# A change to a kernel

A Trainium2 kernel in raw Bass. Each change is traced through the code before it is run; then its result is given, and at the end why.

## The inputs

From the reference program:

~~~python
D_MODEL = 1024
BATCH = 1
SEQ = 256
DEPTH = 2
EPS = 1e-6
M_HEADS = 4
M_DH = D_MODEL // 8
M_W = M_HEADS * M_DH
M_CHUNK = 128
CONV_K = 4
B_HEADS = 8
B_DH = D_MODEL // 16
B_W = B_HEADS * B_DH
MOBA_BLOCK = 256
MOBA_TOPK = 3
MOBA_QCHUNK = 64
C_HEADS = 8
C_DH = D_MODEL // 16
C_VDH = 2 * C_DH
C_W = C_HEADS * C_VDH
C_QBLOCK = 128
PEER_HEADS = 8
PEER_NKEYS = 128
PEER_N = PEER_NKEYS * PEER_NKEYS
PEER_DK = 256
PEER_TOPK = 16
PEER_TOK_CHUNK = 128
IN_EVEN = 4 * M_W + 2 * M_HEADS + 3 * B_W
MIX_EVEN = M_W + B_W
IN_ODD = 4 * C_HEADS * C_DH + C_HEADS * C_VDH
N_EVEN = (DEPTH + 1) // 2
N_ODD = DEPTH // 2
DEPTH_2 = 1
HEAD_DIM = 64
MEM_LEN = 256
GRID_W = 64
NA_HEADS = D_MODEL // (2 * HEAD_DIM)
NA_WIN_ROWS = 8
NA_WIN_COLS = 16
DIL_PAIRS = ((128, 1), (512, 4), (2048, 16))
DIL_GROUPS = len(DIL_PAIRS)
DIL_HEADS_PER_GROUP = D_MODEL // (4 * HEAD_DIM)
DIL_HEADS = DIL_GROUPS * DIL_HEADS_PER_GROUP
DIL_BLOCK = 128
MEM_HEADS = 4
T5_BUCKETS = 32
T5_MAX_DIST = 1024
def setup_inputs(seed=0):
    out = dict(first_inputs(seed))
    for name, value in second_inputs(seed + 1).items():
        if name != "x":
            out[name + "_2"] = value
    return out
def setup_inputs(seed=0):
    import zlib
    import numpy as np
    out = dict(_drawn_inputs(seed))
    spreads = {}
    factors = {'norm_mix_g': 2.987,
     'ev_igate_b': 8.0,
     'ev_mnorm_g': 2.896,
     'ev_qn_g': 3.937,
     'ev_kn_g': 5.23,
     'od_qn_g': 4.071,
     'od_kn_g': 3.066,
     'g_mix_2': 2.908,
     'qk_gain_2': 3.791,
     't5_table_2': 3.173,
     'g_mem_2': 8.0,
     'b_r1_2': 50.44,
     'b_r2_2': 27.112,
     'od_onorm_g': 3.363,
     'na_rpb_2': 5.596,
     'g_ffn_2': 8.0}
    for name, (base, spread) in spreads.items():
        noise = np.random.default_rng([zlib.crc32(name.encode()), seed]).standard_normal(out[name].shape)
        drawn = base * np.exp(spread * noise) if base else spread * noise
        out[name] = jnp.asarray(drawn.astype(out[name].dtype))
    for name, factor in factors.items():
        out[name] = (out[name] * factor).astype(out[name].dtype)
    return out
~~~

## The kernel

This version passes the check below. Parts that the changes do not touch are left out, as marked.

~~~python
import math
from contextlib import ExitStack
import numpy as np
import concourse.bass as bass
from concourse import mybir
F32 = mybir.dt.float32
U32 = mybir.dt.uint32
ALU = mybir.AluOpType
ACT = mybir.ActivationFunctionType
AX = mybir.AxisListType
P = 128
D = 1024
S = 256
T = S // P
KT = D // P
EPS = 1e-6
NEG = -1e30
RING = 4
CH = 512
# ... lines 20 to 35 left out
N_EXP, N_GRP, PER_GRP = 32, 4, 8
ROW_HOMES = (4, 5, 6, 7, 2, 3, 0, 1)
MOE_RING = 6
AHEAD = 8
QUAD = 4
QUADS = N_EXP // QUAD
CAP = P // QUAD
FULL = CAP
PIECES = 12
# ... lines 45 to 84 left out
def weight_stream():
# ... lines 86 to 88 left out
    for n in (2, 3, 0, 1):
        slots.append(("ada", view("ada_w", 0, n * CH), [("part", n), ("quarters", n)]))
    vecs = [("vec", view("ada_w", l, n * CH), [("sum" if l == 0 or n >= 10 else "row", l, n)])
# ... lines 92 to 116 left out
    rows("out0", ("ev_w_out", 0), CH, ("y", CH))
    vec(4)
    for n in range(4):
        slots.append(("wq0", view("peer_wq", 0, n * CH), [("tile0", 0, 4 * n)]))
# ... lines 121 to 131 left out
    for n in range(2):
        rows("out2", ("w_out_2", 0), n * CH, ("y", n * CH))
# ... lines 134 to 137 left out
def attention_segments(stage, v):
# ... lines 139 to 142 left out
    def unit(chunk, base, parts):
        u = len(units)
        units.append(dict(chunk=chunk, base=base, n=len(parts), first=len(segs)))
        for i, (qt, kt, b, bias, val) in enumerate(parts):
            segs.append(dict(u=u, i=i, q=qt[b:b + 64, :], k=kt[b:b + 64, :], bias=bias, v=val, first=i == 0,
                             last=i == len(parts) - 1, keys=(P, S) if bias[0] == "alibi" else (S, S)))
# ... lines 149 to 173 left out
def program(nc, a, out):
    ctx = ExitStack()
    with ctx:
        ctx.enter_context(nc.allow_non_contiguous_dma(reason="small parameter columns"))
        def sb(name, shape, dt=F32):
            return ctx.enter_context(nc.sbuf_tensor(name, shape, dt))
        def sem(name):
            return ctx.enter_context(nc.semaphore(name))
        x = sb("x", [P, T, D])
        h = sb("h", [P, T, D])
        y_g2 = sb("y_g2", [P, 4 * D])
        y = y_g2[:, 0:T * D].rearrange("p (t n) -> p t n", t=T)
        g2 = y_g2[:, T * D:4 * D].rearrange("p (l n) -> p l n", l=2)
        hT = sb("hT", [P, KT, S])
        mod = sb("mod", [P, 5 * D])
        arena = sb("arena", [P, 32768])
        ring = arena[:, 0:RING * KT * CH].rearrange("p (r n) -> p r n", r=RING)
# ... lines 191 to 193 left out
        gvec = sb("gvec", [P, D])
        cst = sb("cst", [P, C_ALL])
        ada_b = sb("ada_b", [24, CH])
# ... lines 197 to 202 left out
        ada_rows = sb("ada_rows", [P, 3, CH])
# ... lines 204 to 215 left out
        ada_part = [work[:, 0:CH], work[:, CH:2 * CH]]
# ... lines 217 to 243 left out
        sp_ = ctx.enter_context(nc.psum_tensor("scores", [P, 2, 512], F32))
        tp = ctx.enter_context(nc.psum_tensor("turned", [P, 2, 512], F32))
# ... lines 246 to 361 left out
        p_in = [sem(f"p_in{i}") for i in range(AHEAD)]
        p_used = sem("p_used")
# ... lines 364 to 368 left out
        out_done = sem("out_done")
# ... lines 370 to 376 left out
        selt_moved = sem("selt_moved")
# ... lines 378 to 382 left out
        down_moved = sem("down_moved")
        scat_done = sem("scat_done")
        scat_read = sem("scat_read")
# ... lines 386 to 390 left out
        turns_of = dict(ada=(2, 0, 3, 1), vec=(2, 3), lead=(0, 1), last=(2, 3, 1, 0))
        place, before, use, taken, held = [], [], [], {}, [0] * RING
        for n, (name, _, _) in enumerate(slots):
            kind = name if name in ("ada", "vec") else "last" if name in ("in2", "out2") else "lead"
# ... lines 395 to 443 left out
        CONVS = 6
        flat_h = h[:, :, :].rearrange("p t n -> p (t n)")
        flat_y = y_g2[:, 0:T * D]
        weighed_w = [flat_y[:, CH * (i - 16):CH * (i - 15)] if i in (16, 17) else flat_h[:, CH * (i % 4):CH * (i % 4 + 1)] for i in range(VECS)]
        logits = {"moba": [work[:, CH * i:CH * (i + 1)] for i in range(4)],
                  "block2": [work[:, 0:3 * CH], flat_h[:, 0:3 * CH]]}
        turned_p = {"moba": [y[:, t, CH:2 * CH] for t in range(T)],
                    "block2": [work[:, 3 * CH:4 * CH], flat_h[:, 3 * CH:4 * CH]]}
        def logit(stage_name, sg, j, t):
# ... lines 453 to 455 left out
            c0 = CH * (j % 6 % 3)
            return slots_[j % 6 // 3][:, c0 + t * S:c0 + (t + 1) * S]
        def unit_logits(stage_name, u, t=None):
# ... lines 459 to 463 left out
            c0 = CH * (j % 6 % 3)
            both = buf[:, c0:c0 + un["n"] * CH].rearrange("p (g t n) -> p t g n", t=T, n=S)
            return both if t is None else both[:, t]
        def score_bank(j):
            return (sp_, gp)[j // 2 % 2][:, j % 2, :]
# ... lines 469 to 475 left out
        def norm_bank(stage_name, b):
            return op[:, 1, :] if stage_name == "moba" else (sp_[:, 0, :], sp_[:, 1, :], op[:, 0, :])[b]
# ... lines 478 to 518 left out
        t5_tab = flat_y[0:T5_BUCKETS, 3 * CH:3 * CH + 12]
        na_pad = tk[0:NA_HEADS * NDR, 5888:5888 + RW]
        moe_slot = [ring[:, place[len(slots) - RING + i], :] for i in range(RING)] + [zbuf[:, 0:4096], tk[:, 0:4096], arena[:, 28672:32768], y_g2[:, :]]
# ... lines 522 to 528 left out
        picked_in = zbuf[:, 6720:6784].rearrange("p (t n) -> p t n", t=T)
        w_in = zbuf[:, 7064:7128].rearrange("p (t n) -> p t n", t=T)
        picked = zbuf[:, 6800:6864].rearrange("p (t n) -> p t n", t=T)
        rank = zbuf[:, 6864:6928].rearrange("p (t n) -> p t n", t=T)
        w_over = zbuf[:, 6928:6992].rearrange("p (t n) -> p t n", t=T)
        below = zbuf[:, 6992:7056].rearrange("p (t n) -> p t n", t=T)
        over = zbuf[:, 7056:7058]
        flag = zbuf[:, 7058:7059].bitcast(U32)
        all_ones = gvec[:, 0:P]
        earlier = gvec[:, P:2 * P]
        xe = mod[:, 0:1024].rearrange("p (k n) -> p k n", k=KT)
        eout = mod[:, 1024:2048]
        selT = mod[:, 2048:2304].rearrange("p (t n) -> p t n", t=T)
        sel = mod[:, 2304:2560].rearrange("p (t n) -> p t n", t=T)
        selg = mod[:, 2560:2816].rearrange("p (t n) -> p t n", t=T)
# ... lines 544 to 549 stand in the diff
        def spill_src(j, e):
            v = w_e[j].rearrange("e (k p) n -> p e k n", p=P)
            if isinstance(e, int):
                return v[:, e, :, :]
            return v[:, bass.ds(e, 1), :, :].rearrange("p o k n -> p (o k) n")
        def piece_place(q, n):
            if isinstance(q, int) and q == 0 and n < AHEAD:
                return n
            return (n + PIECES - AHEAD) % MOE_RING
        def piece_landed(q, n):
            if isinstance(q, int) and q == 0 and n < AHEAD:
                return 16
            if piece_place(q, n) < 4:
                return q * 32 + (32 if n >= AHEAD else 16)
            return q * 32 + (16 if n >= MOE_RING else 0)
        def piece_src(q, n):
            if isinstance(q, int):
# ... lines 567 to 569 left out
        def _(sync):
# ... lines 571 to 597 left out
            def first_piece(n):
                sync.dma_start(moe_slot[n], piece_src(0, n)).then_inc(p_in[n], 16)
            def next_piece(q, n):
                r = piece_place(q, n)
                sync.dma_start(moe_slot[r], piece_src(q, n)).then_inc(p_in[r], 16)
# ... lines 603 to 606 left out
            sync.wait_ge(y_ready, 2)
            for n in range(RING, MOE_RING + 1):
                first_piece(n)
            sync.wait_ge(gemm_done, g_n)
            for n in range(2, RING):
                first_piece(n)
            sync.wait_ge(x_ready, 5 * T)
            first_piece(MOE_RING + 1)
            for n in range(AHEAD, PIECES):
                sync.wait_ge(p_used, n - AHEAD + 1)
                next_piece(0, n)
            for n in range(PIECES):
                sync.wait_ge(p_used, PIECES + n - (AHEAD if n < AHEAD - MOE_RING else MOE_RING) + 1)
                next_piece(1, n)
            with sync.Fori(2, QUADS) as q:
# ... lines 622 to 631 stand in the diff
                for s in range(MOE_RING):
                    e, j = divmod(s, 3)
                    sync.dma_start(spill_view(s, j), spill_src(j, e)).then_inc(p_in[s], 16)
                with sync.Fori(1, N_EXP // 2) as i:
                    for s in range(MOE_RING):
                        e, j = divmod(s, 3)
                        if j < 2:
                            sync.wait_ge(e_up, i * 8 + (4 * e + 2 * j + 2 - 8))
                        else:
                            sync.wait_ge(e_down, i * 8 + (4 * e + 4 - 8))
                        sync.dma_start(spill_view(s, j), spill_src(j, i * 2 + e)).then_inc(p_in[s], 16)
                sync.wait_ge(x_ready, 6 * T)
                sync.wait_ge(out_done, 16 * 2 * T)
                sync.dma_start(out[0].rearrange("(t p) n -> p t n", p=P), x[:]).then_inc(out_done, 16)
                sync.wait_ge(out_done, 16 * (2 * T + 1))
            sync.wait_ge(out_done, 16 * 2 * T)
        @block.gpsimd
        def _(pool):
# ... lines 650 to 654 left out
            def load_gain(n, src):
                if n >= 1:
                    pool.wait_ge(gvec_used, T * n)
                row = bass.AP(tensor=src.tensor, offset=src.offset, ap=[[0, P], [1, D]])
                pool.dma_start(gvec[:], row).then_inc(gvec_in, 16)
            def divide_rows(stage_name):
                units, segs = att[stage_name]
                u0 = unit_base[stage_name]
                for i, sg in enumerate(segs):
# ... lines 664 to 667 left out
                    if sg["keys"][0] == S:
                        c0 = CH * (i % 6 % 3)
                        rows = logits[stage_name][i % 6 // 3][:, c0:c0 + CH].rearrange("p (t n) -> p t n", t=T)
# ... lines 671 to 734 left out
        def _(pe):
            def project(name, part=slice(None), tile=None):
# ... lines 737 to 795 left out
            def turn_rows(rows, halves=2):
                for b in range(halves):
# ... lines 798 to 800 left out
                    for c in range(4):
                        k = 4 * b + c
                        mm = pe.transpose(tp[:, n % 2, c * P:(c + 1) * P], rows[:, k * P:(k + 1) * P], ident)
# ... lines 804 to 816 left out
            def head_spread(stage_name, i):
# ... lines 818 to 822 left out
                for half in range(2):
                    r = 32 * j + 16 * half
                    mm = pe.matmul(tp[64 * half:64 * (half + 1), i % 2, :], ident[:, r:r + 1].to_broadcast([P, 64]),
                                   norm_scale(b), start=True, stop=True)
                mm.then_inc(qk_spread, 1)
            def project_and_norm():
# ... lines 829 to 831 left out
                for m, tile, sums, spreads in steps:
                    project("in2", slice(m, m + 1), tile=tile)
# ... lines 834 to 837 left out
            def attention(stage_name):
# ... lines 839 to 850 left out
                def turn_weights(i):
# ... lines 852 to 855 left out
                    for c in range(T):
                        for t in range(T):
                            if c * P < sg["keys"][t]:
                                mm = pe.transpose(tp[:, i % 2, c * S + t * P:c * S + (t + 1) * P],
                                                  logit(stage_name, sg, i, t)[:, c * P:(c + 1) * P], ident)
                    mm.then_inc(t_done, 1)
                def sum_values(i):
# ... lines 863 to 867 left out
                    for c in range(T):
                        q0 = 0 if c * P < sg["keys"][0] else P
                        rows, c0 = sg["v"]
                        mm = pe.matmul(op[un["base"]:un["base"] + 64, sg["u"] // 2 % 2, q0:S], rows[:, c, c0:c0 + 64],
                                       turned_p[stage_name][i % 2][:, c * S + q0:(c + 1) * S],
                                       start=sg["first"] and c == 0, stop=sg["last"] and c == T - 1, skip_group_check=True)
# ... lines 874 to 883 left out
            def gates():
                for k in range(KT):
                    for part in range(2):
                        mm = pe.matmul(sp_[32 * part:32 * part + 4, part, 0:S], gate_w[:, k, 4 * part:4 * part + 4], hT[:, k, :],
                                       start=k == 0, stop=k == KT - 1)
                mm.then_inc(gates_mm, 1)
            def gate_columns():
# ... lines 891 to 893 left out
                for c, row in enumerate((G_, EM_)):
                    for t in range(T):
                        mm = pe.transpose(tp[:, 0, 4 * (2 * c + t):4 * (2 * c + t) + 4], row[:, t * P:(t + 1) * P], ident[0:4, 0:4])
                mm.then_inc(gates_t, 1)
            def mlstm():
                pe.wait_ge(silu_done, 8)
                pe.wait_ge(gates_c, 1)
                def scores(hh):
# ... lines 902 to 905 left out
                    pe.matmul(tp[:, hh % 2, 0:S], ident[0:4, hh:hh + 1].to_broadcast([4, P]), NM_,
                              start=True, stop=True).then_inc(mm_b, 1)
                    pe.matmul(sp_[:, hh % 2, 0:S], k[:, 0:P], q, start=True, stop=True)
                    pe.matmul(sp_[:, hh % 2, S:S + P], k[:, P:S], q[:, P:S], start=True, stop=True).then_inc(mm_s, 1)
# ... lines 910 to 927 left out
            def turn_keys(l):
# ... lines 929 to 932 left out
                for c in range(2):
                    mm = pe.transpose(sp_[:, 1, c * P:(c + 1) * P], keys[:, c, :], ident)
                mm.then_inc(keys_t, 1)
                pe.wait_ge(keys_m, l + 1)
            def score_first(m):
# ... lines 938 to 940 left out
                for c in range(4):
                    mm = pe.matmul(sp_[:, n % 2, c * P:(c + 1) * P], zt(4 * m + c)[:, 0:P], keysT[:, c % 2, :],
                                   start=True, stop=True)
                mm.then_inc(sub_done, 1)
            def score_part(l, t, head):
# ... lines 946 to 948 left out
                for c in range(2):
                    mm = pe.matmul(sp_[:, n % 2, c * P:(c + 1) * P], zt1[:, head % 2, c, :], keysT[:, c, :], start=True, stop=True)
                mm.then_inc(sub_done, 1)
            summed = [0]
            def sum_row(n):
# ... lines 954 to 956 left out
                for b in range(2):
                    mm = pe.matmul(op[:, b, :], diag[:, n % DIAGS, :], rowbuf[n % ROWS][:, D + b * 512:D + (b + 1) * 512],
# ... lines 959 to 971 left out
            def spread_columns():
                pe.wait_ge(ada_moved, 6)
                for m in range(4):
                    r = 32 * m
                    bank = (gp, tp)[m // 2][:, m % 2, :]
# ... lines 977 to 997 left out
            def turn_tile(src, t):
                for b in range(2):
                    for c in range(4):
                        k = 4 * b + c
                        mm = pe.transpose(tp[:, b, c * P:(c + 1) * P], src[:, t, k * P:(k + 1) * P], ident)
                    mm.then_inc(d_turned, 1)
            def part(t, p):
# ... lines 1005 to 1007 left out
                tok = slice(P, S) if t else slice(0, P)
# ... lines 1009 to 1020 left out
            def sum_squares(t, j):
                pe.wait_ge(d_sq, 4 * t + j + 1)
                pe.matmul(sp_[32 * j:32 * (j + 1), 0, :], blk[:, 48:80], soft[j % 2], start=True, stop=True).then_inc(d_sqsum, 1)
            def spread_roots(t, j):
# ... lines 1025 to 1027 left out
                for half in range(2):
                    r = 32 * j + 16 * half
                    mm = pe.matmul(tp[64 * half:64 * (half + 1), j % 2, :], ident[:, r:r + 1].to_broadcast([P, 64]), root64,
                                   start=True, stop=True)
                mm.then_inc(d_sqspread, 1)
            def head_scores(t, hh):
# ... lines 1034 to 1037 left out
                for c in range(2):
                    mm = pe.matmul(sp_[:, c, hh % 2 * S:hh % 2 * S + nk], zq[64 * c:64 * (c + 1), hh, :], zk[64 * c:64 * (c + 1), hh, 0:nk],
                                   start=True, stop=True)
                mm.then_inc(a_scored, 1)
            def head_turn(t, hh):
# ... lines 1043 to 1046 left out
                for c in range(2):
                    for u in range(t + 1):
                        i = c * (t + 1) + u
                        mm = pe.transpose(tp[:, hh % 2, i * P:(i + 1) * P], soft[n % 3][:, c * S + u * P:c * S + (u + 1) * P], ident)
# ... lines 1051 to 1135 left out
            for m in range(7):
                project("in0", slice(m, m + 1))
                if m == 0:
                    pe.wait_ge(t5_in, 16 * (NA_HEADS + 3))
                    for g in range(DIL_GROUPS):
                        mm = pe.matmul((tp if g < 2 else op)[0:DIL_HPG, g % 2, 0:TW], t5_tab[:, g * DIL_HPG:(g + 1) * DIL_HPG], t5_hot,
# ... lines 1142 to 1146 left out
                if m:
                    project("vec", slice(2 * m - 2, 2 * m))
            for i in range(len(QK["moba"])):
                head_sum("moba", i)
            project("vec", slice(12, 14))
# ... lines 1152 to 1162 left out
            project("vec", slice(14, 16))
# ... lines 1164 to 1167 left out
            for m in range(RING):
                project("wq0", slice(m, m + 1))
                if m == 0:
                    project("vec", slice(16, 18))
                pe.wait_ge(gemm_moved, group_of[phase_slots["wq0"][m], 0] + 1)
                score_first(m)
            project("vec", slice(18, 20))
# ... lines 1175 to 1198 left out
            def expert(s0, i):
                e2 = s0 // 3
                loop = [piece_landed(QUADS - 1, PIECES - 4 + r if r < 4 else r + 2) for r in range(MOE_RING)]
                for j in range(2):
                    pe.wait_ge(p_in[s0 + j], i * 16 + (loop[s0 + j] + 16))
                    w = moe_slot[s0 + j].rearrange("p (k c) -> p k c", k=KT)
                    for b in range(2):
                        if not (isinstance(i, int) and e2 == 0):
                            pe.wait_ge(e_act, i * 4 + (2 * e2 + b - 1))
                        bank = (sp_ if j == 0 else gp)[:, b, :]
# ... lines 1209 to 1214 left out
                pe.wait_ge(p_in[s0 + 2], i * 16 + (loop[s0 + 2] + 16))
                w = moe_slot[s0 + 2].rearrange("p (k c) -> p k c", k=4)
                pe.wait_ge(e_act, i * 4 + (2 * e2 + 2))
                for t in range(T):
                    for n in range(2):
                        if not (isinstance(i, int) and e2 == 0):
                            pe.wait_ge(e_acc, i * 8 + (4 * e2 + 2 * t + n - 3))
                        bank = (tp if t == 0 else op)[:, n, :]
# ... lines 1223 to 1227 left out
            pe.matmul(tp[:, 0, 0:N_EXP], earlier, picked[:, 0, :], start=True, stop=True)
            pe.matmul(tp[:, 0, N_EXP:2 * N_EXP], all_ones, picked[:, 0, :], start=True, stop=False)
            pe.matmul(tp[:, 0, N_EXP:2 * N_EXP], earlier, picked[:, 1, :], start=False, stop=True).then_inc(rank_done, 1)
            pe.wait_ge(over_ready, 1)
            pe.matmul(tp[:, 1, 0:1], all_ones, over[:, 0:1], start=True, stop=True).then_inc(over_sum, 1)
            def first(p):
                return isinstance(p, int) and p == 0
# ... lines 1235 to 1243 left out
            def up(p):
# ... lines 1245 to 1247 left out
                for j in range(2):
                    for kk in range(4):
                        n = 4 * j + kk
                        r = piece_place(p, n)
                        pe.wait_ge(p_in[r], piece_landed(p, n))
                        w = moe_slot[r].rearrange("p (e k c) -> p e k c", e=QUAD, k=2)
                        for k in range(2):
                            for e in range(QUAD):
                                c = slice(e * CAP, (e + 1) * CAP)
                                mm = pe.matmul(gp[c, j, :], xe[:, 2 * kk + k, c], w[:, e, k, :],
                                               start=kk + k == 0, stop=kk == 3 and k == 1, skip_group_check=True)
                        mm.then_inc(p_used, 1)
            def turn_hidden(p):
                pe.wait_ge(up_act, p + 1)
                for f in range(4):
                    mm = pe.transpose(gp[:, 0, f * P:(f + 1) * P], hid_rows[:, f * P:(f + 1) * P], ident)
                mm.then_inc(hid_turned, 1)
# ... lines 1265 to 1276 stand in the diff
                    if before:
                        pe.wait_ge(scat_read, p * 4 - (1 - t))
                    pe.transpose(tp[:, t, 0:P], selg[:, t, :], ident).then_inc(selt_done, 1)
            def down(p):
# ... lines 1281 to 1297 stand in the diff
            turn_sel(0, False)
            turn_hidden(0)
            gather_pair(1)
            down(0)
            with pe.Fori(1, QUADS - 1) as p:
                up(p)
                scatter(p - 1)
                turn_sel(p, True)
                turn_hidden(p)
                gather_pair(p + 1)
                down(p)
            last = QUADS - 1
            up(last)
            scatter(last - 1)
# ... lines 1312 to 1321 stand in the diff
                    expert(0, i)
                    expert(3, i)
        @block.scalar
        def _(act):
            own = [0]
            def link(ins):
                own[0] += 1
                ins.then_inc(act_own, 1)
                act.wait_ge(act_own, own[0])
            def move(name, part=slice(None), tile=None):
                for n in phase_slots[name][part]:
                    for i, grp in enumerate(slots[n][2]):
                        if tile is not None and i != tile:
                            continue
                        g = group_of[n, i]
# ... lines 1337 to 1340 left out
                        elif grp[0] == "quarters":
                            dst = mod[:, grp[1] * CH:(grp[1] + 1) * CH]
                        elif grp[0] == "sum":
                            _, l, m = grp
                            dst = mod[:, m * CH:(m + 1) * CH] if m < 10 else g2[:, l, (m - 10) * CH:(m - 9) * CH]
# ... lines 1346 to 1353 left out
                        else:
                            buf, c0 = grp[2]
                            buf = zn if buf == "zn" else y
                            if grp[0] == "rows":
                                dst = buf[:, grp[1], c0:c0 + CH]
# ... lines 1359 to 1361 left out
                        act.activation(dst, bank, ACT.Copy).then_inc(gemm_moved, 1)
# ... lines 1363 to 1366 left out
            def move_turned_rows(t, halves=2):
                for b in range(halves):
                    n = turned[0]
                    act.wait_ge(turn_done, n + 1)
                    act.activation(hT[:, 4 * b:4 * b + 4, t * P:(t + 1) * P],
                                   tp[:, n % 2, :].rearrange("p (c n) -> p c n", c=4), ACT.Copy).then_inc(turn_moved, 1)
# ... lines 1373 to 1389 left out
            def move_and_norm():
                steps = [(0, None, (0, 1), None), (1, None, (2, 3), None), (2, None, (4, 5), 0), (3, None, (6, 7), None),
                         (4, None, (8, 9), 1), (5, None, (10, 11), None), (6, 0, (), 2), (6, 1, (), None), (7, None, (), None)]
                for m, tile, squares, bank in steps:
                    move("in2", slice(m, m + 1), tile=tile)
# ... lines 1395 to 1400 left out
            def attention(stage_name):
# ... lines 1402 to 1405 left out
                for j in range(len(segs) + lag):
                    i = j - lag
                    if 0 <= i < len(segs):
# ... lines 1409 to 1413 left out
                        if q0:
                            act.activation(pt[:, 0:S], tp[:, i % 2, 0:S], ACT.Copy)
                            act.activation(pt[:, S + P:2 * S], tp[:, i % 2, S + P:2 * S], ACT.Copy).then_inc(t_moved, 1)
                        else:
                            act.activation(pt, tp[:, i % 2, :], ACT.Copy).then_inc(t_moved, 1)
                    if j < len(segs) and segs[j]["last"]:
# ... lines 1420 to 1428 left out
            def gates_in():
                act.wait_ge(gates_mm, 1)
                for part, (dst, c) in enumerate(((I_, 0), (F_, 1))):
                    ins = act.activation(dst, sp_[32 * part:32 * part + 4, part, 0:S], ACT.Identity,
# ... lines 1433 to 1441 left out
            def move_gates():
                act.wait_ge(gates_t, 1)
                act.activation(small[:, 0:16], tp[:, 0, 0:16], ACT.Copy).then_inc(gates_c, 1)
# ... lines 1445 to 1457 left out
            def move_keys(l):
                act.wait_ge(keys_t, l + 1)
                act.activation(keysT, sp_[:, 1, 0:S].rearrange("p (c n) -> p c n", c=2), ACT.Copy).then_inc(keys_m, 1)
            def move_scores(l, t, head):
# ... lines 1462 to 1466 left out
                act.activation(sub[:, head:head + w, :, :], sp_[:, n % 2, 0:w * S].rearrange("p (u c n) -> p u c n", u=w, c=2),
                               ACT.Copy).then_inc(sub_moved, 1)
# ... lines 1469 to 1473 left out
            def weigh_row(n):
# ... lines 1475 to 1479 left out
                link(act.activation(coef[:, c:c + 1], gelu[:, c:c + 1], ACT.Copy, scale=gate[:, c:c + 1]))
                if n >= DIAGS:
                    act.wait_ge(vsum, n - DIAGS + 1)
                act.activation(diag[:, n % DIAGS, :], ident, ACT.Copy, scale=coef[:, c:c + 1]).then_inc(diag_ready, 1)
# ... lines 1484 to 1492 left out
            def first_layer_rows():
                for s in range(2, 110):
# ... lines 1495 to 1499 left out
                    if s >= 26 and (s - 26) % 4 == 0 and (s - 26) // 4 < 6:
                        i = (s - 26) // 4
                        act.wait_ge(ada_spread, i + 1)
                        act.activation(mod[:, (4 + i) * CH:(5 + i) * CH], gp[:, i % 2, :], ACT.Copy).then_inc(ada_moved, 1)
                    if s == 51:
                        act.wait_ge(modc_mm, 1)
                        for m in range(4):
                            ins = act.activation(modc[:, 4 * m:4 * m + 4], (gp, tp)[m // 2][:, m % 2, 0:4], ACT.Copy)
# ... lines 1508 to 1514 left out
            def move_turned_tile(t, first, shifted):
                for b in range(2):
                    act.wait_ge(d_turned, first + b + 1)
                    dst = hT[:, 4 * b:4 * b + 4, t * P:(t + 1) * P]
                    if not shifted:
                        act.activation(dst, tp[:, b, :].rearrange("p (c n) -> p c n", c=4), ACT.Copy).then_inc(d_hT, 1)
                        continue
                    act.wait_ge(modc_ready, 1)
                    for c in range(4):
                        k = 4 * b + c
                        ins = act.activation(dst[:, c, :], tp[:, b, c * P:(c + 1) * P], ACT.Identity,
                                             scale=modc[:, KT + k:KT + k + 1], bias=modc[:, k:k + 1])
                    ins.then_inc(d_hT, 1)
            def move_part(t, p):
                q = q_of(t, p)
                tok = slice(t * P, (t + 1) * P)
# ... lines 1531 to 1533 left out
                if p < 4:
                    ins = act.activation(zq[:, 2 * p:2 * p + 2, :], pair, ACT.Copy)
                elif p < 8:
                    ins = act.activation(zk[:, 2 * (p - 4):2 * (p - 4) + 2, tok], pair, ACT.Copy)
                elif p < IN1:
                    ins = act.activation(zv[:, t, S * (p - 8):S * (p - 7)], src, ACT.Copy)
                elif p < IN1 + OUT1:
                    ins = act.activation(y[:, t, S * (p - IN1):S * (p - IN1 + 1)], src, ACT.Copy)
                else:
                    ins = act.activation(zt1[:, p % 2, :, :], pair, ACT.Copy)
# ... lines 1544 to 1550 left out
            def second_layer(t):
                base = SLOTS * (t + 1)
                for s in range(2, 110):
# ... lines 1554 to 1564 left out
                    if s == 27:
                        act.wait_ge(d_sqsum, 4 * t + 4)
                        act.activation(root64, sp_[:, 0, :], ACT.Sqrt, scale=1.0 / 64, bias=eps[:, 0:1]).then_inc(d_sqroot, 1)
# ... lines 1568 to 1577 left out
                    if 42 <= s < 42 + 2 * C_HEADS and s % 2 == 0:
# ... lines 1579 to 1584 left out
                        act.activation(softT[hh % 2][:, 0:w], tp[:, hh % 2, 0:w], ACT.Copy).then_inc(a_moved, 1)
# ... lines 1586 to 1602 left out
            def memory_rows():
# ... lines 1604 to 1610 left out
                act.activation(zt2(22), gp[:, 0, :], ACT.Copy).then_inc(d_moved, 1)
                rows_to(THIRD + 52)
                act.wait_ge(d_mm, q_of(T, 2))
                act.activation(memv, gp[:, 1, :].rearrange("p (t n) -> p t n", t=T), ACT.Copy).then_inc(d_moved, 1)
# ... lines 1615 to 1623 left out
            for m in range(7):
                move("in0", slice(m, m + 1))
# ... lines 1626 to 1631 left out
                if m:
                    move("vec", slice(2 * m - 2, 2 * m))
# ... lines 1634 to 1637 left out
            move("vec", slice(12, 14))
# ... lines 1639 to 1643 left out
            move("vec", slice(14, 16))
# ... lines 1645 to 1648 left out
            for m in range(RING):
                move("wq0", slice(m, m + 1))
                if m == 0:
                    move("vec", slice(16, 18))
                move_scores(0, 0, 2 * m)
            move("vec", slice(18, 20))
# ... lines 1655 to 1673 left out
            def expert(e2, i):
                for b in range(2):
                    act.wait_ge(e_up, i * 8 + (4 * e2 + b + 1))
                    if not (isinstance(i, int) and e2 == 0):
                        act.wait_ge(e_act, i * 4 + (2 * e2 + b - 1))
                    act.activation(uT[:, 2 * b:2 * b + 2, :], sp_[:, b, :].rearrange("p (c n) -> p c n", c=2),
                                   ACT.Silu).then_inc(e_sig, 1)
            def move_pair(p):
                act.wait_ge(gath_done, p + 1)
                act.activation(xe, op[:, :, :].rearrange("p b (k n) -> p (b k) n", n=P), ACT.Copy).then_inc(xe_moved, 1)
            def silu(p):
                act.wait_ge(p_used, p * PIECES + 8)
                act.activation(hid_rows, gp[:, 0, :], ACT.Silu).then_inc(up_silu, 1)
            def move_hidden(p):
                act.wait_ge(hid_turned, p + 1)
                act.activation(hid, gp[:, 0, :].rearrange("p (f n) -> p f n", f=4), ACT.Copy).then_inc(hid_moved, 1)
            def move_sel(p):
# ... lines 1691 to 1696 stand in the diff
            move_pair(0)
            silu(0)
            move_sel(0)
            move_hidden(0)
            move_pair(1)
            move_down(0)
            with act.Fori(1, QUADS - 1) as p:
                silu(p)
                move_sel(p)
                move_hidden(p)
                move_pair(p + 1)
                move_down(p)
            last = QUADS - 1
# ... lines 1710 to 1716 stand in the diff
                with act.Fori(1, N_EXP // 2) as i:
                    expert(0, i)
                    expert(1, i)
        @block.vector
        def _(v):
            own = [0]
            def link(ins):
                own[0] += 1
                ins.then_inc(dve, 1)
                v.wait_ge(dve, own[0])
            def input_norm():
                for t in range(T):
                    link(v.tensor_tensor_reduce(h[:, t, :], x[:, t, :], x[:, t, :], 1.0, 0.0, ALU.mult, ALU.add,
                                                small[:, 60 + t:61 + t]))
                v.tensor_scalar(small[:, 60:62], small[:, 60:62], 1.0 / D, EPS, ALU.mult, ALU.add).then_inc(sumsq, 1)
# ... lines 1732 to 1738 left out
                for half in range(2):
                    c = slice(half * CH, (half + 1) * CH)
# ... lines 1741 to 1745 left out
                for half in range(2):
                    c = slice(half * CH, (half + 1) * CH)
# ... lines 1748 to 1752 left out
            def modrow(i):
                return mod[:, i * D:(i + 1) * D]
# ... lines 1755 to 1757 left out
            def head_scales(stage_name):
                q = QK[stage_name]
                n0 = qk_base[stage_name]
                for i, (c, g) in enumerate(q):
# ... lines 1762 to 1764 left out
                    v.scalar_tensor_tensor(out=zt2(c), in0=zt2(c), scalar=gains[:, g:g + 1], in1=tp[:, i % 2, :],
                                           op0=ALU.mult, op1=ALU.mult).then_inc(qk_done, 1)
            def attention(stage_name):
# ... lines 1768 to 1772 left out
                for j in range(len(segs) + lag + 2):
                    if stage_name == "moba" and j == len(segs):
                        mlstm_scale()
                    if j < len(segs):
# ... lines 1777 to 1791 left out
                        if sg["last"]:
# ... lines 1793 to 1804 left out
                    if 0 <= i < len(segs) and segs[i]["last"]:
# ... lines 1806 to 1810 left out
                    if i >= 0 and segs[i]["last"] and segs[i]["u"] % 2 == 1:
# ... lines 1812 to 1815 left out
            def weigh(i):
# ... lines 1817 to 1819 left out
                acc = weighed_w[i]
# ... lines 1821 to 1823 left out
                link(v.tensor_scalar(acc, w[:, 0, :], cact[:, 0:1], None, ALU.mult))
                link(v.scalar_tensor_tensor(out=acc[0:24, :], in0=ada_b[:, :], scalar=ident[0:24, 12 * l + m:12 * l + m + 1],
                                            in1=acc[0:24, :], op0=ALU.mult, op1=ALU.add))
                for k in range(1, KT):
                    ins = v.scalar_tensor_tensor(out=acc, in0=w[:, k, :], scalar=cact[:, k:k + 1], in1=acc, op0=ALU.mult, op1=ALU.add)
# ... lines 1829 to 1831 left out
            def weigh_and_gate():
                def convolve(c):
                    acc = work[:, (c % CONVS) * S:(c % CONVS + 1) * S]
                    if c >= CONVS:
                        v.wait_ge(silu_done, c - CONVS + 1)
                    link(v.tensor_scalar(acc, zt(c), convw[:, c, 3:4], None, ALU.mult))
                    for tap in (2, 1, 0):
                        s = 3 - tap
                        ins = v.scalar_tensor_tensor(out=acc[:, s:S], in0=zt(c)[:, 0:S - s], scalar=convw[:, c, tap:tap + 1],
                                                     in1=acc[:, s:S], op0=ALU.mult, op1=ALU.add)
# ... lines 1842 to 1850 left out
                for g in range(DIL_GROUPS):
                    ins = v.tensor_tensor(t5_mask[:, g * TW:(g + 1) * TW], t5_mask[:, g * TW:(g + 1) * TW],
                                          (tp if g < 2 else op)[0:DIL_HPG, g % 2, 0:TW], ALU.add)
# ... lines 1854 to 1875 left out
            def mlstm():
# ... lines 1877 to 1879 left out
                def log_weights(hh):
                    arg = ml_arg[:, hh % 2, :]
                    v.wait_ge(mm_b, hh + 1)
                    v.tensor_tensor(arg[:, 0:S], maskT, tp[:, hh % 2, 0:S], ALU.add)
                    v.tensor_tensor(arg[:, S:S + P], maskT[:, 0:P], tp[:, hh % 2, P:S], ALU.add).then_inc(mm_arg, 1)
                def weights(hh):
# ... lines 1886 to 1891 left out
                    v.scalar_tensor_tensor(out=pt, in0=sp_[:, hh % 2, 0:384], scalar=M_DH ** -0.5, in1=arg,
# ... lines 1893 to 1952 left out
            def pick_round(rows, best, where, r):
                part = slice(8 * r, 8 * r + 8)
# ... lines 1955 to 2007 left out
            def dot_row(n):
# ... lines 2009 to 2013 left out
                v.tensor_tensor_reduce(y[:, t, :], rowbuf[n % ROWS][:, 0:D], h[:, t, :], 1.0, 0.0, ALU.mult, ALU.add,
# ... lines 2015 to 2054 left out
            def sum_of_squares(t):
                link(v.tensor_tensor_reduce(h[:, t, :], x[:, t, :], x[:, t, :], 1.0, 0.0, ALU.mult, ALU.add, small[:, 20:21]))
                v.tensor_scalar(small[:, 20:21], small[:, 20:21], 1.0 / D, EPS, ALU.mult, ALU.add).then_inc(d_sumsq, 1)
            def bias_max(t, hh):
# ... lines 2059 to 2065 left out
                link(v.scalar_tensor_tensor(out=dst, in0=dist[:, (1 - t) * P:(1 - t) * P + nk].unsqueeze(1).to_broadcast([P, 2, nk]),
                                            scalar=-slope(hh), in1=sp_[:, :, hh % 2 * S:hh % 2 * S + nk],
# ... lines 2068 to 2080 left out
            def second_layer(t):
                base = SLOTS * (t + 1)
                for s in range(2, 109):
# ... lines 2084 to 2094 left out
                    if s in (34, 35, 36, 37):
# ... lines 2096 to 2099 left out
                        v.scalar_tensor_tensor(out=z, in0=z, scalar=gains[:, g:g + 1],
                                               in1=tp[:, j % 2, :].rearrange("p (c n) -> p c n", c=4),
# ... lines 2102 to 2151 left out
            def memory_rows():
# ... lines 2153 to 2160 left out
                v.tensor_scalar(small[:, 60:62], small[:, 60:62], 1.0 / D, EPS, ALU.mult, ALU.add).then_inc(sumsq, 1)
# ... lines 2162 to 2301 left out
            link(v.tensor_copy(flat[0], tp[:, 0, 0:2 * N_EXP]))
# ... lines 2303 to 2305 left out
            v.tensor_reduce(over[:, 0:1], tmp.rearrange("p t g n -> p (t g n)"), AX.X, ALU.add).then_inc(over_ready, 1)
            link(v.tensor_tensor(flat[6], flat[3], flat[1], ALU.mult))
            def select(p):
                for e2 in range(QUAD):
                    for t in range(T):
                        def at(q):
                            return q[:, t, p * QUAD + e2:p * QUAD + e2 + 1] if isinstance(p, int) else q[:, t, bass.ds(p * QUAD + e2, 1)]
                        c = slice(e2 * CAP, (e2 + 1) * CAP)
                        v.tensor_scalar(sel[:, t, c], iota_cap, at(rank), at(picked_in), ALU.is_equal, ALU.mult)
                        ins = v.tensor_scalar(selg[:, t, c], iota_cap, at(rank), at(w_in), ALU.is_equal, ALU.mult)
                ins.then_inc(sel_ready, 1)
            def take_up(p):
                v.wait_ge(up_silu, p + 1)
                v.tensor_tensor(hid_rows, hid_rows, gp[:, 1, :], ALU.mult).then_inc(up_act, 1)
            def add_pair(p):
# ... lines 2321 to 2328 stand in the diff
                select(p)
            select(0)
            v.tensor_tensor(flat[4], flat[3], flat[6], ALU.subtract)
            v.wait_ge(over_sum, 1)
            v.tensor_copy(flag, tp[:, 1, 0:1]).then_inc(flag_ready, 1)
            take_up(0)
            next_select(1)
            with v.Fori(1, QUADS - 1) as p:
                take_up(p)
                add_pair(p - 1)
                next_select(p + 1)
# ... lines 2340 to 2346 stand in the diff
                    v.wait_ge(e_up, i * 8 + (4 * e2 + 2 + b + 1))
                    if not (isinstance(i, int) and e2 == 0) and b == 0:
                        v.wait_ge(e_down, i * 8 + 4 * e2)
                    v.tensor_tensor(aT[:, 2 * b:2 * b + 2, :], uT[:, 2 * b:2 * b + 2, :],
                                    gp[:, b, :].rearrange("p (c n) -> p c n", c=2), ALU.mult).then_inc(e_act, 1)
                for t in range(T):
                    if isinstance(i, int):
                        col = w_over[:, t, e2:e2 + 1]
                    else:
                        col = w_over[:, t, bass.ds(i * 2 + e2, 1)]
                    for n in range(2):
                        v.wait_ge(e_down, i * 8 + (4 * e2 + 2 * t + n + 1))
# ... lines 2359 to 2365 stand in the diff
                v.wait_ge(e_acc, 4)
                expert(1, 0)
                with v.Fori(1, N_EXP // 2) as i:
                    v.wait_ge(e_acc, i * 8)
                    expert(0, i)
                    v.wait_ge(e_acc, i * 8 + 4)
                    expert(1, i)
                v.wait_ge(e_acc, 4 * N_EXP)
            v.sem_inc(x_ready, T)
_INS = ["x", "ada_b", "norm_mix_g", "norm_ffn_g", "ev_mnorm_g",
        "od_lam", "od_onorm_g", "peer_keys", "mem_2", "g_mix_2", "na_rpb_2", "t5_table_2", "g_mem_2", "g_ffn_2",
        "b_r1_2", "b_r2_2", "w1_2", "w3_2", "w2_2"]
def kernel(**inputs):
    import numpy as _np
    import concourse.bacc as _bacc
# ... lines 2381 to 2393 left out
    qk = _np.asarray(inputs["qk_gain_2"])[0].reshape(6, 64)
    cols = [_np.asarray(inputs[k])[0] for k in ("ev_qn_g", "ev_kn_g", "od_qn_g", "od_kn_g")] + list(qk)
    col = _np.stack(cols, axis=1)
    gate_b = _np.zeros((P, 2), _np.float32)
    gate_b[0:4, 0] = _np.asarray(inputs["ev_igate_b"])[0]
    gate_b[32:36, 1] = _np.asarray(inputs["ev_fgate_b"])[0]
    routers = _np.concatenate([_np.asarray(inputs["w_r1_2"])[0], _np.asarray(inputs["w_r2_2"])[0]], axis=1)
    def columns(w):
        return _np.asarray(w).reshape(KT, P, -1).transpose(1, 0, 2).reshape(P, -1)
    give("cst", _np.concatenate([
        cst, columns(inputs["c"][0]), _np.concatenate([col, col], axis=0), columns(inputs["norm_mix_g"][1]),
        _np.asarray(inputs["ev_conv_w"])[0].reshape(4, 8, 128).transpose(2, 1, 0).reshape(P, 32),
        columns(_np.asarray(inputs["ev_w_in"])[0][:, 2048:2056]), gate_b, columns(routers)], axis=1).astype(_np.float32))
    def lines(w):
        return w.reshape(-1, P, w.shape[1]).transpose(1, 0, 2).reshape(P, -1)
    give("w_slots", _np.stack([lines(_np.asarray(inputs[name])[l][:, c0:c0 + CH]) for _, (name, l, c0), _ in weight_stream()]))
# ... lines 2410 to 2416 stand in the diff
    program(nc, args, out)
    r = _run(nc, [arrays], core_ids=[0])
    return r.results[0]["out_0_dram"]
~~~

## The check

Each version is built for the chip and then run in the instruction-level simulator with its race detector on. The run must end, and the outputs must be finite and agree with the reference within bounds. A version can fail by a data race, a semaphore race, a deadlock, NaN or inf, wrong values, a read of memory that it has not written, or a refusal by the build. The simulator fills memory that was never written with NaN and refuses most reads of bytes that still belong to an earlier tile.

## Change 1, to the kernel above

~~~diff
--- before.py
+++ after.py
@@ -544,6 +544,8 @@
         hid = mod[:, 2816:3328].rearrange("p (f n) -> p f n", f=4)
         hid_rows = mod[:, 3328:3840]
         block = ctx.enter_context(nc.Block())
+        def piece_bank(n, t):
+            return (tp, op)[n % 2][:, t, n // 2 * S:(n // 2 + 1) * S]
         w_e = [a["w1_2"][0], a["w3_2"][0], a["w2_2"][0]]
         def spill_view(s, j):
             return moe_slot[s].rearrange("p (k c) -> p k c", k=KT if j < 2 else 4)
@@ -622,10 +624,10 @@
                 for n in range(PIECES):
                     sync.wait_ge(p_used, q * PIECES + (n - MOE_RING + 1))
                     next_piece(q, n)
-            for n in range(2 * T):
-                c = slice(n % 2 * CH, (n % 2 + 1) * CH)
-                sync.wait_ge(scat_read, 4 * (QUADS - 1) + n + 1)
-                sync.dma_start(out[0, n // 2 * P:(n // 2 + 1) * P, c], x[:, n // 2, c]).then_inc(out_done, 16)
+            for n in range(4):
+                sync.wait_ge(scat_read, 4 * (QUADS - 1) + 2 * n + 2)
+                sync.dma_start(out[0][:, n * S:(n + 1) * S].rearrange("(t p) n -> p t n", p=P),
+                               x[:, :, n * S:(n + 1) * S]).then_inc(out_done, 16)
             sync.wait_ge(flag_ready, 1)
             with sync.If(sync.value_load(flag[0:1, 0:1], min_val=0, max_val=2 * S) > 0):
                 sync.wait_ge(p_used, PIECES * QUADS)
@@ -1265,12 +1267,17 @@
             def scatter(p):
                 pe.wait_ge(down_moved, p + 1)
                 pe.wait_ge(selt_moved, p * 2 + 2)
-                apart = isinstance(p, int) and p == QUADS - 1
                 for n in range(4):
-                    if n >= 2 and not apart:
+                    if n >= 2:
                         pe.wait_ge(scat_read, p * 4 + (n - 1))
-                    pe.matmul((op if apart and n >= 2 else tp)[:, n % 2, :], selT[:, n // 2, :], eout[:, (n % 2) * 512:(n % 2 + 1) * 512],
+                    pe.matmul(tp[:, n % 2, :], selT[:, n // 2, :], eout[:, (n % 2) * 512:(n % 2 + 1) * 512],
                               start=True, stop=True).then_inc(scat_done, 1)
+            def scatter_piece(n):
+                pe.wait_ge(down_moved, QUADS + n)
+                if n == 0:
+                    pe.wait_ge(selt_moved, QUADS * 2)
+                for t in range(T):
+                    pe.matmul(piece_bank(n, t), selT[:, t, :], eout[:, n * S:(n + 1) * S], start=True, stop=True).then_inc(scat_done, 1)
             def turn_sel(p, before):
                 pe.wait_ge(sel_ready, p + 1)
                 for t in range(T):
@@ -1281,17 +1288,18 @@
                 pe.wait_ge(hid_moved, p + 1)
                 if not first(p):
                     pe.wait_ge(down_moved, p)
-                for f in range(4):
-                    n = 8 + f
-                    r = piece_place(p, n)
-                    pe.wait_ge(p_in[r], piece_landed(p, n))
-                    w = moe_slot[r].rearrange("p (e c) -> p e c", e=QUAD)
-                    for b in range(2):
+                for b in range(4):
+                    r = piece_place(p, 8 + b)
+                    pe.wait_ge(p_in[r], piece_landed(p, 8 + b))
+                    w = moe_slot[r].rearrange("p (e f c) -> p e f c", e=QUAD, f=4)
+                    for f in range(4):
                         for e in range(QUAD):
                             c = slice(e * CAP, (e + 1) * CAP)
-                            mm = pe.matmul(sp_[c, b, :], hid[:, f, c], w[:, e, b * 512:(b + 1) * 512],
+                            mm = pe.matmul(sp_[c, b // 2, b % 2 * S:(b % 2 + 1) * S], hid[:, f, c], w[:, e, f, :],
                                            start=f == 0, stop=f == 3, skip_group_check=True)
                     mm.then_inc(p_used, 1)
+                    if isinstance(p, int) and p == QUADS - 1:
+                        scatter_piece(b)
             gather_pair(0)
             up(0)
             pe.wait_ge(flag_ready, 1)
@@ -1312,10 +1320,9 @@
             turn_sel(last, True)
             turn_hidden(last)
             down(last)
-            scatter(last)
             with pe.If(pe.value_load(flag[0:1, 0:1], min_val=0, max_val=2 * S) > 0):
-                pe.wait_ge(scat_read, 4 * QUADS)
-                pe.wait_ge(down_moved, QUADS)
+                pe.wait_ge(scat_read, 4 * QUADS + 4)
+                pe.wait_ge(down_moved, QUADS + 3)
                 expert(0, 0)
                 expert(3, 0)
                 with pe.Fori(1, N_EXP // 2) as i:
@@ -1691,6 +1698,10 @@
                 for t in range(T):
                     act.wait_ge(selt_done, p * 2 + (t + 1))
                     act.activation(selT[:, t, :], tp[:, t, 0:P], ACT.Copy).then_inc(selt_moved, 1)
+            def move_last():
+                for n in range(4):
+                    act.wait_ge(p_used, PIECES * QUADS - 3 + n)
+                    act.activation(eout[:, n * S:(n + 1) * S], sp_[:, n // 2, n % 2 * S:(n % 2 + 1) * S], ACT.Copy).then_inc(down_moved, 1)
             def move_down(p):
                 act.wait_ge(p_used, p * PIECES + PIECES)
                 act.activation(eout, sp_[:, :, :].rearrange("p b n -> p (b n)"), ACT.Copy).then_inc(down_moved, 1)
@@ -1710,7 +1721,7 @@
             silu(last)
             move_sel(last)
             move_hidden(last)
-            move_down(last)
+            move_last()
             with act.If(act.value_load(flag[0:1, 0:1], min_val=0, max_val=2 * S) > 0):
                 expert(0, 0)
                 expert(1, 0)
@@ -2321,8 +2332,13 @@
                 for n in range(4):
                     v.wait_ge(scat_done, p * 4 + (n + 1))
                     acc = x[:, n // 2, (n % 2) * 512:(n % 2 + 1) * 512]
-                    apart = isinstance(p, int) and p == QUADS - 1 and n >= 2
-                    v.tensor_tensor(acc, acc, (op if apart else tp)[:, n % 2, :], ALU.add).then_inc(scat_read, 1)
+                    v.tensor_tensor(acc, acc, tp[:, n % 2, :], ALU.add).then_inc(scat_read, 1)
+            def add_last():
+                for n in range(4):
+                    for t in range(T):
+                        v.wait_ge(scat_done, 4 * (QUADS - 1) + 2 * n + t + 1)
+                        acc = x[:, t, n * S:(n + 1) * S]
+                        v.tensor_tensor(acc, acc, piece_bank(n, t), ALU.add).then_inc(scat_read, 1)
             def next_select(p):
                 v.wait_ge(gath_done, p)
                 v.wait_ge(selt_done, p * 2)
@@ -2340,7 +2356,7 @@
             last = QUADS - 1
             take_up(last)
             add_pair(last - 1)
-            add_pair(last)
+            add_last()
             def expert(e2, i):
                 for b in range(2):
                     v.wait_ge(e_sig, i * 4 + (2 * e2 + b + 1))
@@ -2359,7 +2375,7 @@
                         bank = (tp if t == 0 else op)[:, n, :]
                         acc = x[:, t, n * 512:(n + 1) * 512]
                         v.scalar_tensor_tensor(out=acc, in0=bank, scalar=col, in1=acc, op0=ALU.mult, op1=ALU.add).then_inc(e_acc, 1)
-            v.wait_ge(scat_read, 4 * QUADS)
+            v.wait_ge(scat_read, 4 * QUADS + 4)
             with v.If(v.value_load(flag[0:1, 0:1], min_val=0, max_val=2 * S) > 0):
                 v.wait_ge(out_done, 16 * 2 * T)
                 expert(0, 0)
@@ -2410,7 +2426,7 @@
     give("w_parts", _np.stack([lines(_np.asarray(inputs[name])[l][:, c0:c0 + S]) for name, l, c0 in part_stream()]))
     w1, w3, w2 = (_np.asarray(inputs[k])[0] for k in ("w1_2", "w3_2", "w2_2"))
     ups = [w.reshape(QUADS, QUAD, 4, 2, P, 512).transpose(0, 2, 4, 1, 3, 5).reshape(QUADS, 4, P, KT * CH) for w in (w1, w3)]
-    down = w2.reshape(QUADS, QUAD, 4, P, D).transpose(0, 2, 3, 1, 4).reshape(QUADS, 4, P, KT * CH)
+    down = w2.reshape(QUADS, QUAD, 4, P, 4, S).transpose(0, 4, 3, 1, 2, 5).reshape(QUADS, 4, P, KT * CH)
     give("moe_pieces", _np.concatenate(ups + [down], axis=1))
     give("peer_uv", _np.concatenate([_np.asarray(inputs["peer_u"]), _np.asarray(inputs["peer_v"])], axis=2))
     out = nc.dram_tensor("out_0_dram", (1, S, D), _mybir.dt.float32, kind="ExternalOutput").ap()
~~~

### Trace

1. The hunks in order.
- `piece_bank(n, t)`: a view of `tp` or `op`, bank t, columns 0:256 or 256:512.
- sync: four stores of 256 columns over both token tiles, waiting on `scat_read`.
- PE: `scatter` loses its `apart` branch; `scatter_piece` is added.
- PE: `down` loops over column blocks b outside and f inside, writes quarter columns of `sp_`, and calls `scatter_piece(b)` in the last quad.
- PE: final `scatter(last)` goes; the If waits become 4*QUADS+4 and QUADS+3.
- ACT: `move_last` replaces `move_down(last)`.
- DVE: `add_last` replaces `add_pair(last)`; the final wait rises by 4.
- Host: new packing of `w2`.

2. Constants. QUAD=4, so QUADS=8, CAP=32, PIECES=12, S=256, T=2. The last quad is p=7.

3. Do the packed weights match the view? `w2` (32,512,1024) becomes (q8, e4, f4, P, b4, c256). Transpose (0,4,3,1,2,5) gives (q, b, P, e, f, c), 4*4*256=4096 per partition. The kernel reads piece 8+b as `"p (e f c) -> p e f c"`, and multiplies `hid[:, f, c]` by `w[:, e, f, :]`. Contraction chunk f and columns b*256.. agree. Output `sp_[c, b // 2, b % 2 * S:...]` is flat column b*256, as `move_down` flattens it. Values agree.

4. Do accumulation groups break? For b=0, expert e owns quadrant 32e:32e+32 of bank 0; f=0 starts, f=3 stops, 16 matmuls. For b=1, `start=f == 0` clears the bits of the same bank and quadrants, but the b=0 sums are complete by then. The Trainium skill's PSUM page says `first_mm` clears bits over the bank and quadrants, not data. So the halves survive. Within one b, different e use different quadrants, which that page calls independent.

5. Counts in `down(7)`. `p_used` on entry is 7*12+8=92. b=0 makes 93; `move_last` n=0 waits 96-3+0=93. n=3 waits 96. `down_moved` is 7 on entry (seven `move_down`); n=0 makes 8. `scatter_piece(0)` waits QUADS+0=8, `scatter_piece(3)` waits 11. PE issues b=0, then waits for ACT, which needs only b=0. No cycle. The If waits 11, the exact total.

6. Does PE write `sp_` bank 0 for b=1 while ACT reads b=0 from it? `scatter_piece(0)` stands before b=1 on PE and waits `down_moved` 8, incremented by that ACT copy. Ordered. The same line serves b=2 and b=3.

7. `eout`: ACT writes columns 0:256 after `p_used` 93. The former reader is `scatter(6)`, earlier on PE, whose matmuls finish in program order, so 93 covers it. Later ACT writes, such as 256:512, touch no bytes piece 0 reads. `selT`: `move_sel(7)` wrote it, and `scatter_piece(0)` waits `selt_moved` 16 = 2*8.

8. Are `tp` and `op` free? `turn_sel(7)` waits `scat_read` 27 and 28, so `add_pair(6)` has read `tp`; ACT has copied `tp[:, t, 0:P]` by `selt_moved` 16. `op` was read by `move_pair(7)`, earlier on ACT than `move_last`; `down_moved` 8 or 9 covers that.

9. DVE counts. `scat_done` is 28 after seven scatters. `add_last` waits 28+2n+t+1: 29, 30 for n=0, 33 for n=2, t=0, and 36 last. PE adds one per t, in that order. `scat_read` ends at 36 = 4*QUADS+4. Each add has one PSUM input and an SBUF accumulator, and writes SBUF, which is legal.

10. Is the PSUM reuse of banks ordered? Piece 0 is `tp[:, t, 0:256]`, piece 1 `op[:, t, 0:256]`, piece 2 `tp[:, t, 256:512]`, piece 3 `op[:, t, 256:512]`. All eight regions have different bytes. `scatter_piece(2)` waits `down_moved` 10 only; nothing ties it to `scat_read` 29 or 30. So PE's write in `tp` bank 0, columns 256:512, is not semaphore-ordered after DVE's read of columns 0:256 of that bank. By the Trainium skill's PSUM page, simultaneous accesses to one bank and quadrant collide even at disjoint columns, and guards should go by bank. This is a real gap.

11. How near in time do they come? After piece 0 completes, DVE has two adds of 256 columns. PE meanwhile runs 16 fp32 matmuls of N=256 for b=1, waits for an ACT copy, does two scatters, runs 16 more for b=2 and waits for another copy. DVE has no other queued work than these adds. The adds should end long before piece 2 starts; pieces 1 and 3 have the same distance. No byte is shared, so only a detector that treats an unordered bank as shared memory objects.

12. Does the kernel share banks by halves elsewhere? `head_scores` writes `sp_[:, c, hh % 2 * S:...]`, alternating halves of both banks, and DVE reads the same half. Its waits are left out, so this only suggests that byte-disjoint halves are tolerated.

13. Stores. Sync waits 28+2n+2: 30, 32, 34, 36, exactly after both t adds of block n. `out[0][:, n*S:...]` rearranged is (128, 2, 256), matching `x[:, :, ...]`. `out_done` reaches 64=16*2*T, the value awaited; the rare branch still waits it before altering `x`. Later adds touch other columns, so no store races.

14. Other paths: in the Fori, p is symbolic, so the `isinstance` test excludes the scatter; `down(0)` too. `p_used` still rises once per slot, after its last reader, so refills are safe. `scatter(6)` uses plain `tp` waits as before.

15. Weighing: values, counts, bits and stores hold. The riskiest access is piece 2 and piece 3 writing a bank that DVE reads at other columns. No line orders it; `piece_bank`'s disjoint halves close it by bytes, and 32 matmuls with ACT waits separate it in time. The forecast is a pass, with a bank race as the serious alternative.

Verdict before the run: it passes the check (chance of passing: 60 in 100).

### Result

The version failed with a data race.

~~~text
PsumBankConflict: PSUM bank conflict (core 0): PE WRITE(turned) and the earlier DVE READ(turned) both use PSUM bank 4, partitions 0-31, and nothing orders them: the earlier instruction is DVE instruction #2893 and engine PE is only synchronized with DVE instructions through #2892.
Prior Instruction I-17615 : DVE TensorTensor wait:S[scat_done]>=29 out=[dt.float32@x_set:[[2048, 128], [1, 256]]] in=[dt.float32@x_set:[[2048, 128], [1, 256]], dt.float32@turned_set:[[1024, 128], [1, 256]]] op=AluOpType.add  update:S[scat_read]++1
Current Instruction I-7644 :  PE Matmult wait:S[down_moved]>=10 out=[dt.float32@turned_set+256:[[1024, 128], [1, 256]]] in=[dt.float32@mod_set+1536:[[5120, 128], [1, 256]], dt.float32@mod_set+2048:[[5120, 128], [1, 128]]] start_tensor_calc=True stop_tensor_calc=True tile_size=(128, 128) tile_position=(0, 0)  update:S[scat_done]++1
~~~

## Trying a fix

Step 10 found this: the message's PE write at `down_moved` 10 is `scatter_piece(2)`, t=0, in `turned` bank 4; the DVE read at `scat_done` 29 is its piece 0 add. PE needs that add's `scat_read`; piece 2's other bank and piece 3's `op` banks need likewise.

~~~diff
--- before.py
+++ after.py
@@ -1278,4 +1278,6 @@
                     pe.wait_ge(selt_moved, QUADS * 2)
                 for t in range(T):
+                    if n >= 2:
+                        pe.wait_ge(scat_read, 4 * (QUADS - 1) + 2 * (n - 2) + t + 1)
                     pe.matmul(piece_bank(n, t), selT[:, t, :], eout[:, n * S:(n + 1) * S], start=True, stop=True).then_inc(scat_done, 1)
             def turn_sel(p, before):
~~~

PE now waits for `scat_read` 29 and 30 before piece 2 and 31 and 32 before piece 3, each the add that last read the same bank. Those adds need only scatters already issued, so no cycle arises, and no total changes. `sp_` banks are guarded by `down_moved`. A fault hidden behind the first, in the stores or the left-out lines, is the remaining risk and looks small. Chance of passing: 90 in 100.

The patched version passed the check.

The run confirms that the eight adds, the eight scatters and the four stores now pass together; the patched version was not run on a chip. It cures the fault: each second piece waits for the add that read its own bank, no later one. What goes is PE's freedom to start pieces 2 and 3, and what follows them on PE, before those adds end. The waits on the `op` banks were not tested alone; the message named only `turned`.

## Why change 1 failed

The rule that decides the case is a PSUM one: accesses by two engines to one bank and quadrant need an order, whichever columns they touch. It comes from the check's message and from the Trainium skill's PSUM page, which guards by bank × quadrant and says that simultaneous access at different columns raises an error and can corrupt reads, so the missing order is a fault on a chip too. Whether the two accesses would overlap there was not run.

Before the change, `apart` gave each of the last quad's four scatters a bank of its own, and the other quads kept `pe.wait_ge(scat_read, p * 4 + (n - 1))` before a bank was reused.

The trace in hindsight. Step 10 found the pair and cited the bank rule, yet step 15 closed it with "disjoint halves close it by bytes" and a gap in time. Neither is an ordering: matmul counts on PE bound nothing on DVE.

Step 11 made the fault depend on whether a detector would object to byte-disjoint accesses, although step 10 had already cited the rule that they break. Step 12 then drew tolerance from `head_scores`, whose waits are not printed, so it was evidence of nothing.

The lines of `scatter` before the change pointed the other way: a separate bank or a wait on `scat_read`. `scatter_piece` reuses each bank of `tp` and `op` with neither; the patched version adds the wait. The counts in steps 5 and 9 and the packing in step 3 agree with the code.

To carry over. When a change lets two engines access one PSUM bank on the same 32-partition quadrant, check that semaphores order their accesses, whichever comes first; different columns and a long stretch of work between them are not an order.
